# A change to a kernel

A Trainium2 kernel in raw Bass. Each change is traced through the code before it is run; then its result is given, and at the end why.

## The inputs

From the reference program:

~~~python
D_MODEL = 1024
BATCH = 1
SEQ = 256
DEPTH = 1
HEAD_DIM = 64
NSA_HEADS = 8
NSA_KV_GROUPS = 2
NSA_HPG = NSA_HEADS // NSA_KV_GROUPS
NSA_WIDTH = NSA_HEADS * HEAD_DIM
NSA_KV_COLS = NSA_KV_GROUPS * HEAD_DIM
FOX_HEADS = 8
FOX_WIDTH = FOX_HEADS * HEAD_DIM
CMP_BLOCK = 32
CMP_STRIDE = 16
CMP_HIDDEN = 256
SEL_BLOCK = 64
SEL_TOPN = 16
SEL_Q_BLOCK = 32
WINDOW = 512
Q_BLOCK = 128
N_EXPERTS = 32
TOP_K = 4
D_FF = D_MODEL
SWIGLU_LIMIT = 7.0
SWIGLU_ALPHA = 1.702
RMS_EPS = 1e-6
NEG_INF = -1e30
FORCED_SCORE = 1e9
S1 = NSA_WIDTH
S2 = S1 + 6 * NSA_KV_COLS
S3 = S2 + 3 * NSA_HEADS
S4 = S3 + 3 * FOX_WIDTH
S5 = S4 + FOX_HEADS
D_IN = S5 + 2 * D_MODEL
kernel_name = 'hybrid_nsa_fox_moe_block'
~~~

The reference program's inputs, by name, type and shape:

~~~text
x: float32 [1, 256, 1024]
g_attn: float32 [1, 1024]
w_in: float32 [1, 1024, 4896]
qn_nsa: float32 [1, 64]
kn_cmp: float32 [1, 64]
kn_sel: float32 [1, 64]
kn_win: float32 [1, 64]
pos_cmp_k: float32 [1, 32, 64]
w_ck1: float32 [1, 2048, 256]
b_ck1: float32 [1, 256]
w_ck2: float32 [1, 256, 64]
b_ck2: float32 [1, 64]
pos_cmp_v: float32 [1, 32, 64]
w_cv1: float32 [1, 2048, 256]
b_cv1: float32 [1, 256]
w_cv2: float32 [1, 256, 64]
b_cv2: float32 [1, 64]
b_nsa_gate: float32 [1, 24]
qn_fox: float32 [1, 64]
kn_fox: float32 [1, 64]
b_forget: float32 [1, 8]
w_up_nsa: float32 [1, 512, 1024]
w_up_fox: float32 [1, 512, 1024]
b_merge: float32 [1, 2048]
w_out: float32 [1, 1024, 1024]
g_mlp: float32 [1, 1024]
w_router: float32 [1, 1024, 32]
b_router: float32 [1, 32]
w_e_gate: float32 [1, 32, 1024, 1024]
b_e_gate: float32 [1, 32, 1024]
w_e_up: float32 [1, 32, 1024, 1024]
b_e_up: float32 [1, 32, 1024]
w_e_down: float32 [1, 32, 1024, 1024]
b_e_down: float32 [1, 32, 1024]
~~~

## The kernel

This version passes the check below. Parts that the changes do not touch are left out, as marked.

~~~python
import itertools
from contextlib import ExitStack
import concourse.bass as bass
from concourse import mybir
ALU = mybir.AluOpType
ACT = mybir.ActivationFunctionType
F32 = mybir.dt.float32
F32R = mybir.dt.float32r
I32 = mybir.dt.int32
AX = mybir.AxisListType
P = 128
T = 256
NT = T // P
# ... lines 14 to 16 left out
DE = DH + 1
# ... lines 18 to 20 left out
NC = 16
CMP_BLOCK, CMP_STRIDE = 32, 16
E = 32
C = 64
ROUNDS = T // C
# ... lines 26 to 34 left out
STEPS = 4
SLOPES = [2.0 ** (-8.0 * (h + 1) / HN) for h in range(HN)]
# ... lines 37 to 42 left out
def build(nc, a, out):
    with ExitStack() as ctx:
        def sb(name, shape, dt=F32):
            return ctx.enter_context(nc.sbuf_tensor(name, shape, dt))
        def sem(name):
            return ctx.enter_context(nc.semaphore(name))
        banks = [ctx.enter_context(nc.psum_tensor(f"bank{i}", [P, 512], F32)) for i in range(4)]
        bank45 = ctx.enter_context(nc.psum_tensor("bank45", [P, 2, 512], F32))
        bank67 = ctx.enter_context(nc.psum_tensor("bank67", [P, 2, 512], F32))
        PJ = [banks[0], banks[1]]
        S = [banks[2], banks[3]]
        TB = [bank45[:, 0, :], bank45[:, 1, :]]
        OB = [bank67[:, 0, :], bank67[:, 1, :]]
        LAST_BANKS = [[[banks[2], banks[3]], TB], [OB, [banks[0], banks[1]]]]
        LAST_DOWN = [banks[1], banks[0]]
        POOL_ADDS = [(0, 1, 1), (1, 0, 1)]
        PROJ = [bank67[:, 0, :], bank67[:, 1, :], banks[2], banks[3]] + [banks[0], banks[1]] * 4
        LIFT = [banks[0], banks[1], banks[2], banks[3], bank67[:, 0, :], bank67[:, 1, :], banks[0], banks[1]]
        FIRST_BANKS = [banks[2], banks[0], bank67[:, 0, :], bank45[:, 0, :]]
        LOGITS = [banks[0], banks[2]]
        LAST_TURN = [TB[0], banks[2]]
        with ExitStack() as parts:
            w_hi, w_lo = (parts.enter_context(nc.sbuf_tensor(n, [P, KD, 512], F32R)) for n in ("w_hi", "w_lo"))
            hT_hi, hT_lo = (parts.enter_context(nc.sbuf_tensor(n, [P, KD, T], F32R)) for n in ("hT_hi", "hT_lo"))
        ring = sb("ring", [P, EX_SLOTS, 4096])
        with ExitStack() as parts:
            xT_hi, xT_lo = (parts.enter_context(nc.sbuf_tensor(n, [P, KD, T], F32R)) for n in ("xT_hi", "xT_lo"))
        spare = sb("spare", [P, 2, 4096])
        x = sb("x", [P, NT, D])
        with ExitStack() as parts:
            oT_hi = parts.enter_context(nc.sbuf_tensor("oT_hi", [P, 4, 2, T], F32R))
        xn = sb("xn", [P, NT, D])
        rows = ring[:, 7, :]
        with ExitStack() as parts:
            oT_lo = parts.enter_context(nc.sbuf_tensor("oT_lo", [P, 4, 2, T], F32R))
# ... lines 78 to 88 stand in the diff
        scaled = sb("scaled", [P, 21])
        w_c2 = late[:, 1024:1280].rearrange("p (v c n) -> p v c n", v=2, c=2)
        w_r = sb("w_r", [P, KD, E])
        ident = sb("ident", [P, P])
        causal = sb("causal", [P, T])
        upto = sb("upto", [P, P])
        before = upto
# ... lines 96 to 99 left out
        slot_no = sb("slot_no", [P, C])
        t_pos = sb("t_pos", [P, NT])
        small = sb("small", [P, 760])
        route = heads[:, 5632:5632 + (ROUNDS * E + 2 * STEPS) * 4]
# ... lines 104 to 106 left out
        e_sel = sb("e_sel", [P, 2, 2 * C], F32R)
# ... lines 108 to 126 left out
        mergeT = late[:, :].rearrange("p (c t) -> p c t", t=T)
        def feat(off, n):
            return heads[0:DE, off:off + n * T].rearrange("p (h t) -> p h t", t=T)
        qT = heads[:, 0:1024].rearrange("p (i t) -> p i t", t=T)
        ksT, kwT = heads[:, 1024:1280], heads[:, 1280:1536]
        fqT, fkT = feat(3072, HF), feat(5120, HF)
        yT_hi, yT_lo = hT_hi, hT_lo
        def hb(off, n=512):
            return heads[:, off:off + n]
# ... lines 136 to 142 stand in the diff
        b_down = heads[0:E, 6176:7200]
        bias_hi = oT_hi[:, 0:2].rearrange("p a b t -> p (a b t)").rearrange("p (m n) -> p m n", m=2)
        sq = [work[:, 512 * i:512 * i + 512] for i in range(2)]
        blk = [work[:, 1024 + 512 * i:1536 + 512 * i].rearrange("p (m g i) -> p m g i", m=16, g=G) for i in range(2)]
        sm = [work[:, 384 * i:384 * i + 384] for i in range(2)]
        pr = [work[:, 768 + 384 * i:1152 + 384 * i] for i in range(2)]
        prT = [work[:, 1536 + 384 * i:1920 + 384 * i] for i in range(2)]
        cur = [0]
        def sm_(n, shape=None, **kw):
            v = small[:, cur[0]:cur[0] + n]
            cur[0] += n
            assert cur[0] <= 760
            return v.rearrange(shape, **kw) if shape else v
        ss = sm_(2); rr = sm_(2); minus_half = sm_(8)
        ssq = sm_(8); rrq = sm_(8)
        gates = sm_(64, "p (t n) -> p t n", t=NT)
        gate = sm_(48, "p (t n) -> p t n", t=NT)
        fa = sm_(16, "p (t h) -> p t h", t=NT); fb = sm_(16, "p (t h) -> p t h", t=NT)
        nmx = sm_(4, "p (b t) -> p b t", t=NT)
        sums = sm_(48, "p (n t) -> p n t", t=NT)
        inv_sum = sm_(4, "p (u t) -> p u t", t=NT)
        csum = sm_(16); ck_ss = sm_(2); ck_r = sm_(2)
        lg = sm_(64, "p (t e) -> p t e", t=NT); top8 = sm_(16, "p (t e) -> p t e", t=NT)
        above = sm_(64, "p (t e) -> p t e", t=NT)
        tot = sm_(8)
        b_router = sm_(E)
# ... lines 169 to 174 stand in the diff
        hid_a, hid_b = late[:, 3200:3328], late[:, 3328:3456]
        ck64 = late[0:NC, 3456:3456 + G * DH]
        ck_sq = late[0:NC, 3600:3728]
        vc16 = late[0:NC, 3728:3856]
# ... lines 179 to 181 left out
        cp = work[:, 1024:1280]
        cpT = work[:, 1280:1536].rearrange("p (t q) -> p t q", t=NT)
        tmp_up = work[:, 0:T]
        equal = work[:, 256:320].rearrange("p (t e) -> p t e", t=NT)
        count = work[:, 320:384].rearrange("p (t e) -> p t e", t=NT)
        chosen = work[:, 384:448].rearrange("p (t e) -> p t e", t=NT)
# ... lines 188 to 195 stand in the diff
        x_in = [sem(f"x_in{t}") for t in range(NT)]
        vec_in, small_in, ebias_in, bdown_in, out_sent = map(sem, (
            "vec_in", "small_in", "ebias_in", "bdown_in", "out_sent"))
        gain_rows_in, w_c2_in, w_r_in = map(sem, ("gain_rows_in", "w_c2_in", "w_r_in"))
# ... lines 200 to 238 left out
        hotw_made, hotw_turned, hotT_made = sem("hotw_made"), sem("hotw_turned"), sem("hotT_made")
        half_done = {m: sem(f"expert_{m}_half_done") for m in ("gate", "up", "down")}
        mat_done = {m: sem(f"expert_{m}_done") for m in ("gate", "up", "down")}
        g_made, sig_made, up_read, eh_made, eh_turned, ehT_made = map(sem, (
# ... lines 243 to 248 stand in the diff
        spread_copied, pool_added = sem("last_spread_copied"), sem("last_added_by_pool")
        def gain_of(r):
            return vcol[:, r:r + 1]
        WIDE = [([q_tok[:, t, i] for t in range(NT)], qT[:, i, :], scaled[:, 16 + i:17 + i]) for i in range(4)] \
            + [([k[:, t] for t in range(NT)], kT, gain_of(row)) for k, kT, row in ((ks_tok, ksT, R_KS), (kw_tok, kwT, R_KW))]
        N_WIDE = len(WIDE)
        UNITS = [(fk_tok, fkT, 2 * i, gain_of(R_KF)) for i in range(4)] \
# ... lines 256 to 263 left out
        block = ctx.enter_context(nc.Block())
# ... lines 265 to 345 left out
        def ex_place(m, h, u, first=False):
# ... lines 347 to 358 left out
        def _(sp):
# ... lines 360 to 425 left out
            def load_spares():
                for h in range(2):
                    if h == 0:
                        sp.wait_ge(proj_done, 12)
                    sp.dma_start(spare[:, h, :], source("gate", h, E - STEPS)).then_inc(spare_in[h], 16)
# ... lines 431 to 436 left out
            def expert_body(base, u, last=False, body=BODY):
# ... lines 438 to 446 left out
                for i, (m, h, back) in enumerate(body):
# ... lines 448 to 450 left out
                    first = isinstance(it, int) and it == 1
# ... lines 452 to 498 left out
            total = sp.value_load(total_i[0:1, 0:1], min_val=E, max_val=ROUNDS * E)
            last_step = sp.value_load(total_i[0:1, 1:2], min_val=E - 1, max_val=ROUNDS * E - 1)
            more = sp.value_load(total_i[0:1, 2:3], min_val=0, max_val=ROUNDS * E - E)
            last_base = sp.snap(sp.to_reg(more + (E - STEPS)), min_val=E - STEPS, max_val=ROUNDS * E - STEPS)
# ... lines 503 to 510 left out
            sp.wait_ge(half_done["gate"], total)
            load_quarters(1)
            xo = x[:, :, :].rearrange("p t (h c n) -> p t h c n", h=2, c=2)
            for c in range(2):
                for t in range(NT):
                    done = [[(w in POOL_ADDS) for w in itertools.product(range(2), range(NT), range(2))
                             if w <= (c, t, 1)].count(by) for by in (False, True)]
                    sp.wait_ge(last_added, done[0])
                    if done[1]:
                        sp.wait_ge(pool_added, done[1])
                    dst = out[0, P * t:P * t + P, :].rearrange("p (h c n) -> p h c n", h=2, c=2)
                    sp.dma_start(dst[:, :, c, :], xo[:, t, :, c, :]).then_inc(out_sent, 16)
            sp.wait_ge(out_sent, 64)
        @block.gpsimd
        def _(pool):
# ... lines 526 to 585 left out
            for i, (c, t, h) in enumerate(POOL_ADDS):
                o = 512 * h + 256 * c
                pool.wait_ge(spread_copied, i + 1)
                nc.gpsimd.tensor_tensor(x[:, t, o:o + 256], x[:, t, o:o + 256], by_pool[i], ALU.add).then_inc(pool_added, 1)
        @block.scalar
        def _(act):
# ... lines 592 to 600 left out
            def keep_high(j):
                parts, names = split_piece(j)
# ... lines 603 to 607 left out
            def keep_high_tile(t, j):
                act.wait_ge(hT_made, 2 * t + j + 1)
                k, q = slice(4 * j, 4 * j + 4), slice(P * t, P * t + P)
                nc.scalar.activation(xT_hi[:, k, q], hT[:, k, q], ACT.Copy).then_inc(hT_hi_made, 1)
            def keep_high_lead(k):
                act.wait_ge(kv_in[(0, 1, 2, 2, 3, 3)[k]], 16)
                nc.scalar.activation(w_hi[:, k, :], view["kv"][:, k, :], ACT.Copy).then_inc(hi_made, 1)
# ... lines 615 to 628 left out
            def keep_high_normed(i):
                act.wait_ge(h_scaled, i + 1)
                ks = slice(2 * i, 2 * i + 2)
                nc.scalar.activation(hT_hi[:, ks, :], hT[:, ks, :], ACT.Copy).then_inc(hn_hi_made, 1)
            def two(ap):
                return ap.unsqueeze(2).to_broadcast([P, G, 2, DH])
            def keep_unit_a(n):
                act.wait_ge(turned, n + 1)
                if n < N_WIDE:
                    _, dst, gain = WIDE[n]
                    ins = nc.scalar.activation(dst, TB[0][:, 0:T], ACT.Copy, scale=gain)
                else:
                    _, dst, h0, gain = UNITS[n - N_WIDE]
                    ins = nc.scalar.activation(dst[:, h0:h0 + 2, :], TB[0][0:DE, :].rearrange("p (h t) -> p h t", h=2), ACT.Copy,
                                               scale=gain[0:DE, :])
# ... lines 644 to 656 left out
            for i in range(12):
# ... lines 658 to 671 left out
                if b == 0:
# ... lines 673 to 676 left out
                    nc.scalar.activation(sq[i % 2][:, 0:P], ps[:, 256:384], ACT.Square, scale=r).then_inc(proj_read_a, 1)
                elif b == 1:
                    nc.scalar.activation(vw[:, t], ps[:, 128:256].rearrange("p (g d) -> p g d", g=G), ACT.Copy, scale=r)
                    nc.scalar.activation(sq[i % 2][:, 0:P], ps[:, 0:128], ACT.Square, scale=r).then_inc(proj_read_a, 1)
                    if t == 1:
                        act.wait_ge(gates_kept, 2)
                        nc.scalar.activation(gate[:, :, :], gates[:, :, 0:24], ACT.Tanh, scale=0.5).then_inc(gates_tanh, 1)
                        nc.scalar.activation(fa[:, :, :], gates[:, :, 24:32], ACT.Abs).then_inc(f_abs, 1)
                        act.wait_ge(f_abs, 1)
                        nc.scalar.activation(fb[:, :, :], fa[:, :, :], ACT.Exp, scale=-1.0).then_inc(f_exp, 1)
                        act.wait_ge(f_exp, 1)
                        nc.scalar.activation(fa[:, :, :], fb[:, :, :], ACT.Ln, bias=1.0).then_inc(f_ln, 1)
                elif b == 5:
                    nc.scalar.activation(fv[:, t], ps[:, :].rearrange("p (h d) -> p h d", h=HF), ACT.Copy, scale=r).then_inc(proj_read_a, 1)
                else:
                    nc.scalar.activation(sq[i % 2], ps[:, :], ACT.Square, scale=r).then_inc(proj_read_a, 1)
                if i == 7:
                    act.wait_ge(hid_in, 1)
                    nc.scalar.activation(hid_b, hid_b, ACT.Tanh, scale=0.7978845608028654).then_inc(hid_tanh, 1)
# ... lines 696 to 716 left out
            def keep_high_o(mix):
                act.wait_ge(o_done, mix + 1)
                for j in range(2):
                    nc.scalar.activation(oT_hi[:, OT_PLACE[2 * mix + j]], OB[j].rearrange("p (k t) -> p k t", k=2),
                                         ACT.Copy).then_inc(oT_hi_made, 1)
            for i in range(PAIRS):
                if i == 9:
                    keep_high_o(0)
                for u in range(2):
                    m = 2 * i + u
                    act.wait_ge(s_max, m + 1)
                    nc.scalar.activation(sm[u][:, 0:P], sm[u][:, 0:P], ACT.Exp, scale=-1.0, bias=nmx[:, u, 0:1],
                                         accum_out=sums[:, m, 0:1])
                    nc.scalar.activation(sm[u][:, P:384], sm[u][:, P:384], ACT.Exp, scale=-1.0, bias=nmx[:, u, 1:2],
# ... lines 731 to 736 left out
            for c in range(KD):
# ... lines 738 to 740 left out
                nc.scalar.activation(yT_hi[:, c, :], LIFT[c][:, 0:T], ACT.Copy).then_inc(yT_hi_made, 1)
            for kk in range(4, KD):
                act.wait_ge(out_used, kk - 3)
                keep_high(OUT + kk)
                if kk == 5:
                    act.wait_ge(ebias_in, 16 * 8)
                    nc.scalar.activation(bias_hi, e_bias[:, :, :], ACT.Copy).then_inc(bias_hi_made, 1)
# ... lines 748 to 750 left out
            for t in range(NT):
                act.wait_ge(inv_made, N_INV - NT + t + 1)
                last = nc.scalar.activation(xn[:, t, :].rearrange("q (h k p) -> q h p k", h=2, p=P),
                                            x[:, t, :].rearrange("q (h p k) -> q h p k", h=2, p=P),
                                            ACT.Copy, scale=rr[:, t:t + 1])
# ... lines 756 to 776 stand in the diff
            total = act.value_load(total_i[0:1, 0:1], min_val=E, max_val=ROUNDS * E)
            for u in range(1, STEPS):
                expert(u, False)
            more = act.value_load(total_i[0:1, 2:3], min_val=0, max_val=ROUNDS * E - E)
            last_base = act.snap(act.to_reg(more + (E - STEPS)), min_val=E - STEPS, max_val=ROUNDS * E - STEPS)
            with act.Fori(STEPS, last_base, STEPS) as base:
                for u in range(STEPS):
# ... lines 784 to 792 stand in the diff
        @block.vector
        def _(dve):
            n = [0]
            def step(ins):
# ... lines 797 to 800 left out
            def row_mean(t):
                dve.wait_ge(squared, t + 1)
                nc.vector.tensor_scalar(rr[:, t:t + 1], ss[:, t:t + 1], 1.0 / D, EPS, ALU.mult, ALU.add).then_inc(mean_made, 1)
# ... lines 804 to 813 left out
            def keep_low_tile(t, js=(0, 1)):
                q = slice(P * t, P * t + P)
                for j in js:
                    ks = slice(4 * j, 4 * j + 4)
                    dve.wait_ge(hT_made, 2 * t + j + 1)
                    dve.wait_ge(hT_hi_made, 2 * t + j + 1)
                    nc.vector.tensor_tensor(xT_lo[:, ks, q], hT[:, ks, q], xT_hi[:, ks, q], ALU.subtract).then_inc(hT_lo_made, 1)
# ... lines 821 to 838 left out
            def keep_low_normed(i):
                dve.wait_ge(hn_hi_made, i + 1)
                ks = slice(2 * i, 2 * i + 2)
                nc.vector.tensor_tensor(hT_lo[:, ks, :], hT[:, ks, :], hT_hi[:, ks, :], ALU.subtract).then_inc(hn_lo_made, 1)
# ... lines 843 to 847 left out
            def head_mean(i, n_heads):
# ... lines 849 to 851 left out
                nc.vector.tensor_scalar(rrq[:, 0:n_heads], ssq[:, 0:n_heads], 1.0 / DH, EPS, ALU.mult, ALU.add).then_inc(mean_made, 1)
# ... lines 853 to 858 left out
            def keep_gates(t):
                dve.wait_ge(proj_read_a, 3 + t)
                nc.vector.scalar_tensor_tensor(out=gates[:, t], in0=PROJ[2 + t][:, 256:288], scalar=rr[:, t:t + 1], in1=b_gate,
                                               op0=ALU.mult, op1=ALU.add).then_inc(gates_kept, 1)
# ... lines 863 to 875 left out
            def make_blocks(v):
                dve.wait_ge(kv_turned, v + 1)
                tb = TB[v].rearrange("p (g t) -> p g t", g=G)
                for par in range(2):
                    lo = 64 * par
                    for half in range(2):
# ... lines 882 to 885 left out
                        dst = blk[v][lo:lo + 64, 8 * half:8 * half + 8, :, 0:NC - 1].rearrange("p m g i -> p g i m")
# ... lines 887 to 898 left out
            nc.vector.tensor_tensor(fb[:, :, :], fa[:, :, :], gates[:, :, 24:32], ALU.subtract).then_inc(f_neg, 1)
# ... lines 900 to 936 left out
            def keep_unit(n):
                dve.wait_ge(turned, n + 1)
                if n < N_WIDE:
                    _, dst, gain = WIDE[n]
                    ins = nc.vector.tensor_scalar(dst, TB[1][:, 0:T], gain, None, ALU.mult)
                else:
                    _, dst, h0, gain = UNITS[n - N_WIDE]
# ... lines 944 to 950 left out
            nc.vector.scalar_tensor_tensor(out=hflat, in0=hid_b, scalar=1.0, in1=hid_a, op0=ALU.add, op1=ALU.mult).then_inc(hid_made, 1)
            head_scale(7, 0, HF, fk_tok[:, 1, :, 0:DH])
            dve.wait_ge(f_summed, 1)
            nc.vector.tensor_tensor(before[:, :], upto[:, :], ident[:, :], ALU.subtract).then_inc(order_made, 1)
# ... lines 955 to 967 left out
            nc.vector.tensor_scalar(ck_r[0:NC, :], ck_ss[0:NC, :], 1.0 / DH, EPS, ALU.mult, ALU.add).then_inc(mean_made, 1)
# ... lines 969 to 999 left out
            nc.vector.tensor_tensor(c3, c3, col(csum, NC), ALU.subtract).then_inc(cs_max, 1)
# ... lines 1001 to 1013 left out
            nc.vector.tensor_copy(cpT, S[1][:, 0:T].rearrange("p (t q) -> p t q", t=NT)).then_inc(cpT_made, 1)
            keep_unit(11)
            keep_unit(13)
            def row_max(i, u):
                m = 2 * i + u
                mask, scale = causal, (-SLOPES[(i % 4) + 4 * u] if i < 8 else -1.0)
# ... lines 1020 to 1024 left out
                nc.vector.tensor_tensor_reduce(sm[u][:, P:384], S[u][:, P:384], mask[:, :], scale, -NEG * 2,
                                               ALU.add, ALU.min, nmx[:, u, 1:2]).then_inc(s_max, 1)
# ... lines 1027 to 1042 left out
            def keep_low_o(mix):
                for j in range(2):
                    dve.wait_ge(oT_hi_made, 2 * mix + j + 1)
                    i = OT_PLACE[2 * mix + j]
                    nc.vector.tensor_tensor(oT_lo[:, i], OB[j].rearrange("p (k t) -> p k t", k=2),
                                            oT_hi[:, i], ALU.subtract).then_inc(oT_lo_made, 1)
# ... lines 1049 to 1063 left out
            def keep_low_y(c):
                dve.wait_ge(yT_hi_made, c + 1)
                nc.vector.tensor_tensor(yT_lo[:, c, :], LIFT[c][:, 0:T], yT_hi[:, c, :], ALU.subtract).then_inc(yT_lo_made, 1)
            dve.wait_ge(merge_made, 16)
            for c in range(KD):
# ... lines 1069 to 1072 left out
                nc.vector.tensor_tensor(nsa, tmp_up, nsa, ALU.add).then_inc(y_made, 1)
# ... lines 1074 to 1089 left out
            for m in range(2):
                nc.vector.scalar_tensor_tensor(out=bias_parts[:, m, :], in0=bias_hi[:, m, :], scalar=less_hi[:, 0:1],
                                               in1=e_bias[:, m, :], op0=ALU.mult, op1=ALU.add).then_inc(bias_made, 1)
# ... lines 1093 to 1098 left out
            def mean_of(t):
                nc.vector.tensor_scalar(rr[:, t:t + 1], ss[:, t:t + 1], 1.0 / D, EPS, ALU.mult, ALU.add).then_inc(mean_made, 1)
# ... lines 1101 to 1116 left out
            def choose(t):
# ... lines 1118 to 1128 left out
                nc.vector.tensor_tensor(chosen[:, t, :], above[:, t, :], count[:, t, :], ALU.add).then_inc(sel_made, 1)
            def place(t):
# ... lines 1131 to 1133 left out
                nc.vector.scalar_tensor_tensor(out=hot[:, t, :, :], in0=slot_no[:, :].unsqueeze(1).to_broadcast([P, 2, C]), scalar=1.0,
                                               in1=above[:, t, 0:2].unsqueeze(2).to_broadcast([P, 2, C]),
                                               op0=ALU.add, op1=ALU.is_equal).then_inc(hot_made, 1)
            def keep_first(half):
                for i in range(2):
                    dve.wait_ge(first_gathered, 2 * half + i + 1)
                    c = 4 * half + 2 * i
                    nc.vector.tensor_tensor((ex_lead[0], ex_tail)[half][:, 2 * i:2 * i + 2, :],
                                            FIRST_BANKS[2 * half + i][:, 0:2 * P].rearrange("p (k s) -> p k s", k=2),
                                            col(gain_m[:, c:c + 2], 2 * C), ALU.mult).then_inc(first_rows, 1)
# ... lines 1144 to 1150 left out
            nc.vector.tensor_tensor(lg[:, :, :], logits, top8[:, :, 0:1].to_broadcast([P, NT, E]), ALU.subtract).then_inc(lg_moved, 1)
# ... lines 1152 to 1162 left out
            for t in range(NT):
                last = nc.vector.tensor_tensor(rt[:, :, :, t], above[:, t, :].unsqueeze(1).to_broadcast([P, ROUNDS, E]),
                                               col(round_off[:, :], E), ALU.add)
# ... lines 1166 to 1170 left out
            step(nc.vector.tensor_reduce(tot[:, 0:1], S[1][:, 0:E], AX.X, ALU.max))
            step(nc.vector.tensor_scalar(tot[:, 1:2], tot[:, 0:1], float(C), None, ALU.is_gt))
            for r in range(2, ROUNDS):
                step(nc.vector.scalar_tensor_tensor(out=tot[:, 1:2], in0=tot[:, 0:1], scalar=float(C * r), in1=tot[:, 1:2],
                                                    op0=ALU.is_gt, op1=ALU.add))
            step(nc.vector.tensor_scalar(tot[:, 2:3], tot[:, 1:2], float(E), float(E), ALU.mult, ALU.add))
            nc.vector.tensor_scalar(tot[:, 3:4], tot[:, 2:3], -1.0, None, ALU.add)
            step(nc.vector.tensor_scalar(tot[:, 4:5], tot[:, 2:3], -float(E), None, ALU.add))
            nc.vector.tensor_copy(total_i[:, :], tot[0:1, 2:5]).then_inc(route_made, 1)
            def expert(it, u, first, ends=False):
# ... lines 1181 to 1188 left out
                if not first:
                    keep_hT(it)
                if not first and not ends:
                    keep_x(it, u)
                if u % 2 == 0:
                    for t in range(NT):
                        for i in range(2):
                            j = 4 * (2 + i) + t
# ... lines 1197 to 1209 stand in the diff
                    add_rows(it - 1)
                dve.wait_ge(mat_done["up"], it + 1)
                if ends:
                    dve.wait_ge(sig_made, it + 1)
                    for i in range(2):
                        rows_g, rows_s, up = (w.rearrange("q (p k) -> q p k", k=4)[:, :, 2 * i:2 * i + 2]
                                              for w in (e_g, e_sig, banks[2][:, :]))
                        step(nc.vector.tensor_scalar(up, up, LIMIT, -LIMIT, ALU.min, ALU.max))
                        step(nc.vector.scalar_tensor_tensor(out=rows_g, in0=up, scalar=1.0, in1=rows_g, op0=ALU.add, op1=ALU.mult))
                        nc.vector.tensor_tensor(e_h.rearrange("q (k p) -> q p k", k=4)[:, :, 2 * i:2 * i + 2], rows_g, rows_s,
                                                ALU.mult).then_inc(eh_made, 1)
                    return
                nc.vector.tensor_scalar(banks[2][:, :], banks[2][:, :], LIMIT, -LIMIT, ALU.min, ALU.max).then_inc(up_read, 1)
                dve.wait_ge(up_read, it + 1)
                dve.wait_ge(g_made, it + 1)
                dve.wait_ge(sig_made, it + 1)
                chain(nc.vector.scalar_tensor_tensor(out=e_g, in0=banks[2][:, :], scalar=1.0, in1=e_g, op0=ALU.add, op1=ALU.mult))
# ... lines 1227 to 1232 stand in the diff
            def next_sel(it, u):
                e1 = (it + 1) & (E - 1)
                sel = sel_cols[:, :, e1:e1 + 1] if isinstance(e1, int) else sel_cols[:, :, bass.ds(e1, 1)]
                dve.wait_ge(half_done["up"], it)
                nc.vector.tensor_copy(e_sel[:, (u + 1) % 2, :].rearrange("p (h s) -> p h s", h=2),
                                      sel.to_broadcast([P, 2, C])).then_inc(sel_ready, 1)
            def keep_x(i, u):
                if u % 2 == 0:
                    dst, c = ex_tail, 4
                else:
                    dst, c = ex_lead[((u + 1) // 2) % 2], 0
                dve.wait_ge(gathered, i)
                nc.vector.tensor_tensor(dst, banks[0][:, :].rearrange("p (k s) -> p k s", s=2 * C),
                                        col(gain_m[:, c:c + 4], 2 * C), ALU.mult).then_inc(ex_made, 1)
            def add_rows(i):
                for j in range(4):
                    t, h = j // 2, j % 2
                    dve.wait_ge(spread_done, i * 4 + j + 1)
                    ins = nc.vector.tensor_tensor(x[:, t, 512 * h:512 * h + 512], x[:, t, 512 * h:512 * h + 512],
                                                  bank67[:, j % 2, :], ALU.add)
                    ins.then_inc(added if t == 0 else rows_added, 1)
            dve.wait_ge(comb_turned, 1)
            nc.vector.tensor_copy(combT, OB[1][0:E, 0:T].rearrange("p (t q) -> p t q", t=NT)).then_inc(combT_made, 1)
            expert(0, 0, True)
            dve.wait_ge(route_made, 1)
            total = dve.value_load(total_i[0:1, 0:1], min_val=E, max_val=ROUNDS * E)
            for u in range(1, STEPS):
                expert(u, u, False)
            more = dve.value_load(total_i[0:1, 2:3], min_val=0, max_val=ROUNDS * E - E)
            last_base = dve.snap(dve.to_reg(more + (E - STEPS)), min_val=E - STEPS, max_val=ROUNDS * E - STEPS)
            with dve.Fori(STEPS, last_base, STEPS) as base:
                for u in range(STEPS):
# ... lines 1265 to 1275 stand in the diff
                    for h in range(2):
                        if (c, t, h) in POOL_ADDS:
                            continue
                        dve.wait_ge(last_spread, 2 * NT * c + 2 * t + h + 1)
                        o = 512 * h + 256 * c
                        nc.vector.tensor_tensor(x[:, t, o:o + 256], x[:, t, o:o + 256], LAST_BANKS[c][t][h][:, 256 * c:256 * c + 256],
                                                ALU.add).then_inc(last_added, 1)
        @block.tensor
        def _(pe):
# ... lines 1285 to 1302 left out
            def project(i, name, n, between={}):
# ... lines 1304 to 1308 left out
                b, q = i // 2, slice(P * t, P * t + P)
# ... lines 1310 to 1329 left out
            def turn_heads(n):
# ... lines 1331 to 1335 left out
                else:
                    src, dst, h0, gain = UNITS[n - N_WIDE]
# ... lines 1338 to 1392 left out
            mm(OB[1][:, 0:T], ones[:, :], diag_r.rearrange("p t q -> p (t q)"), start=True, stop=True).then_inc(r_spread, 1)
# ... lines 1394 to 1487 left out
            def scores(i):
                if i < 8:
# ... lines 1490 to 1494 left out
                    for u in range(2):
                        mm(S[u][:, P:384], qT[rows_of(u), i % 4, P:T], kT[rows_of(u), :], start=True, stop=True).then_inc(s_done, 1)
                    return
                for u in range(2):
# ... lines 1499 to 1501 left out
                    mm(S[u][:, P:384], fqT[:, h, P:T], fkT[:, h, :], start=True, stop=True).then_inc(s_done, 1)
# ... lines 1503 to 1658 left out
            def product(m, h, bank, lhs, it, base, u, first=False, in_last=False, place=None):
                place = ex_place(m, h, u, first) if place is None else place
# ... lines 1661 to 1663 left out
                else:
                    s, nth = EX_ORDER[place % EX_SLOTS], place // EX_SLOTS + 1 - (left_out(place) if in_last else 0)
                    pe.wait_ge(ring_in[s], n_in[s] + 16 * nth + base * (16 * fills // STEPS))
                    w = ring[:, s, :].rearrange("p (k n) -> p k n", k=4)
                if h == 0 and m != "down" and not (first and m == "gate"):
                    pe.wait_ge(sel_ready, it + 1)
                    mm(bank[:, :], e_sel[:, u % 2, :], bias_parts[:, (m == "up") * 1, :], start=True, stop=False)
                for k in range(4):
                    kk = 4 * h + k
                    if not first and isinstance(base, int) and k == 2 and place - EX_SLOTS in range(len(second_in)):
                        pe.wait_ge(second_in[place - EX_SLOTS], 16)
                    if first and m == "gate":
                        pe.wait_ge(first_rows, kk // 2 + 1)
                    kept = in_last and u == STEPS - 1 and (m, kk) == ("up", KD - 1)
                    if kept:
                        pe.wait_ge(kept_in, 32)
                    for half in range(2):
                        last = mm(bank[C * half:C * half + C, :], lhs(kk), kept_row[half] if kept else w[:, k, 512 * half:512 * half + 512],
                                  start=(kk == 0 and m == "down"), stop=(kk == KD - 1))
                    if first and k == 1 and (m, h) != ("up", 1):
                        last.then_inc(quarter_done, 1)
                last.then_inc((half_done, mat_done)[h][m], 1)
            def scatter(i, t, biases=False):
                if biases and t == 0:
# ... lines 1688 to 1694 stand in the diff
                for h in range(2):
                    if t == 1:
# ... lines 1697 to 1703 stand in the diff
            def h_of(kk):
                return e_hT[:, kk % 4, kk // 4, :]
            def turn_hot(done):
                pe.wait_ge(hotw_made, done)
                for t in range(NT):
                    last = nc.tensor.transpose(bank45[:, 1, P * t:P * t + P], hotw[:, t, :, :].rearrange("p u s -> p (u s)"), ident[:, :])
                last.then_inc(hotw_turned, 1)
            def turn_h(done):
                pe.wait_ge(eh_made, done)
                for k in range(4):
                    last = nc.tensor.transpose(bank45[:, 0, P * k:P * k + P], e_h[:, P * k:P * k + P], ident[:, :])
                last.then_inc(eh_turned, 1)
            def first_expert():
                product("gate", 0, banks[1], x_of(0), 0, 0, 0, True)
                product("up", 0, banks[2], x_of(0), 0, 0, 0, True)
                gather_first(1)
                product("gate", 1, banks[1], x_of(0), 0, 0, 0, True)
                turn_weights()
                product("up", 1, banks[2], x_of(0), 0, 0, 0, True)
            def expert(base, u, in_last=False):
# ... lines 1724 to 1727 left out
                product("gate", 0, banks[1], x_of(u), it, base, u, False, in_last)
# ... lines 1729 to 1735 left out
                product("down", 0, banks[3], h_of, it - 1, base, u - 1, False, in_last)
                product("down", 1, banks[3], h_of, it - 1, base, u - 1, False, in_last)
# ... lines 1738 to 1754 left out
            total = pe.value_load(total_i[0:1, 0:1], min_val=E, max_val=ROUNDS * E)
# ... lines 1756 to 1759 left out
            last_base = pe.snap(pe.to_reg(more + (E - STEPS)), min_val=E - STEPS, max_val=ROUNDS * E - STEPS)
# ... lines 1761 to 1777 left out
            pe.wait_ge(hotT_made, it)
# ... lines 1779 to 1781 left out
            for i in range(2):
                pe.wait_ge(eh_made, total + i)
                for k in range(2 * i, 2 * i + 2):
                    last = nc.tensor.transpose(LAST_TURN[i][:, P * k:P * k + P], e_h[:, P * k:P * k + P], ident[:, :])
# ... lines 1786 to 1788 left out
            for h in range(2):
                place = ex_place("down", h, STEPS - 1)
                s, nth = EX_ORDER[place % EX_SLOTS], place // EX_SLOTS + 1 - left_out(place)
                w_last.append((s, n_in[s] + 16 * nth + last_base * (16 * fills // STEPS)))
            def last_product(h, k, c):
                w = ring[:, w_last[h][0], :].rearrange("p (k n) -> p k n", k=4)
                for half in range(2):
                    o = 512 * half + 256 * c
                    last = mm(LAST_DOWN[c][C * half:C * half + C, 256 * c:256 * c + 256], last_hT[:, k, h, :], w[:, k, o:o + 256],
                              start=(h == 0 and k == 0), stop=(h == 1 and k == 3))
                return last
            for h in range(2):
                pe.wait_ge(ring_in[w_last[h][0]], w_last[h][1])
                if h == 0:
                    pe.wait_ge(ehT_made, total + 1)
# ... lines 1804 to 1814 left out
                if h == 0:
                    scatter(it - 1, 0)
            pe.wait_ge(hotT_made, total)
            for c in range(2):
# ... lines 1819 to 1828 stand in the diff
        'w_e_down', 'b_e_down']
def kernel(**inputs):
    import numpy as _np
    import concourse.bacc as _bacc
# ... lines 1833 to 1844 left out
~~~

## The check

Each version is built for the chip and then run in the instruction-level simulator with its race detector on. The run must end, and the outputs must be finite and agree with the reference within bounds. A version can fail by a data race, a semaphore race, a deadlock, NaN or inf, wrong values, a read of memory that it has not written, or a refusal by the build. The simulator fills memory that was never written with NaN and refuses most reads of bytes that still belong to an earlier tile. The race detector takes semaphore waits and drains, with what follows from them, as order. Queue order serves between TensorE's matmuls and transposes, except in the row-tile case below; on another engine it does not order a compute instruction's write after an earlier compute instruction's read, whatever the distance. It also counts as data races, when nothing orders them, two engines on one PSUM bank and 32-partition quadrant, reads included; two matmuls from different row tiles of one tiling mode into one bank and quadrant; and two Pool instructions in which different Q7 cores both read or both write the same 16 partitions, the cores being counted from each operand's start partition. A wait on an engine's compute instruction covers its earlier compute instructions. Most reads of SBUF or PSUM bytes last written under another tensor's name are refused, padding included.

## Change 1, to the kernel above

~~~diff
--- before.py
+++ after.py
@@ -78,11 +78,17 @@
         with ExitStack() as parts:
             parts.enter_context(nc.sbuf_tensor("expert_rows", [P, 1536], F32))
             bias_parts = parts.enter_context(nc.sbuf_tensor("bias_parts", [P, 2, 512], F32R))
+            parts.enter_context(nc.sbuf_tensor("expert_values", [P, 2048], F32))
+            y_hi = parts.enter_context(nc.sbuf_tensor("y_hi", [P, 512], F32R))
         OT_PLACE = (0, 3, 1, 2)
         heads = sb("heads", [P, 7200])
         hT = heads[:, 4096:6144].rearrange("p (k t) -> p k t", t=T)
         e_bias = heads[:, 2048:3072].rearrange("p (m n) -> p m n", m=2)
         late = ring[:, 6, :]
+        with ExitStack() as parts:
+            y_lo = parts.enter_context(nc.sbuf_tensor("y_lo", [P, 512], F32R))
+            parts.enter_context(nc.sbuf_tensor("hot_rows", [P, 384], F32))
+            hotT, last_hotT = (parts.enter_context(nc.sbuf_tensor(n, [P, NT, P], F32R)) for n in ("hotT", "last_hotT"))
         work = sb("work", [P, 2304])
         vrow = rows[0:R_ALL, 3712:3712 + P]
         vcol = sb("vcol", [P, R_ALL])
@@ -136,7 +142,7 @@
         hflat_x = heads[:, 0:2048]
         ex_lead = [hflat_x[:, 512 * i:512 * i + 512].rearrange("p (k s) -> p k s", s=2 * C) for i in range(2)]
         ex_tail = hflat_x[:, 1024:1536].rearrange("p (k s) -> p k s", s=2 * C)
-        e_g, e_sig, kept_0, e_h, e_y = (hb(2560 + 512 * i) for i in range(5))
+        e_g, e_sig, kept_0, e_h = (hb(2560 + 512 * i) for i in range(4))
         kept_row = [kept_0, work[:, 1792:2304]]
         last_hT = hb(0).rearrange("p (k h s) -> p k h s", h=2, s=C)
         e_hT = hb(5120).rearrange("p (k h s) -> p k h s", h=2, s=C)
@@ -169,6 +175,7 @@
         now = sm_(16)
         slopes = sm_(HN)
         b_gate = sm_(32)
+        slot_w = sm_(2)
         diag_r = work[:, 2048:2304].rearrange("p (t q) -> p t q", t=NT)
         assert cur[0] <= 760
         hid = late[:, 3072:3200].rearrange("p (v c n) -> p v c n", v=2, c=2)
@@ -188,8 +195,6 @@
         comb = work[:, 448:512].rearrange("p (t e) -> p t e", t=NT)
         hot = work[:, 1536:1792].rearrange("p (t u s) -> p t u s", t=NT, u=2)
         hotw = work[:, 640:896].rearrange("p (t u s) -> p t u s", t=NT, u=2)
-        hotT = work[:, 896:1152].rearrange("p (t q) -> p t q", t=NT)
-        last_hotT = work[:, 1152:1408].rearrange("p (t q) -> p t q", t=NT)
         by_pool = [hb(2560 + 256 * i, 256) for i in range(2)]
         combT = work[0:E, 1152:1408].rearrange("p (t q) -> p t q", t=NT)
         logits = work[:, 1472:1536].rearrange("p (t e) -> p t e", t=NT)
@@ -243,6 +248,7 @@
             "g_made", "sig_made", "up_read", "eh_made", "eh_turned", "ehT_made"))
         y_kept, spread_done, added, rows_added = map(sem, (
             "y_kept", "spread_done", "added", "rows_added"))
+        y_lo_made, slot_w_made = sem("y_lo_made"), sem("slot_weights_made")
         last_in = [sem(f"last_down_{h}_second_half_in") for h in range(2)]
         last_down, last_spread, last_added = sem("last_down_half"), sem("last_spread"), sem("last_added")
         kept_in = sem("kept_row_in")
@@ -756,21 +762,16 @@
             last.then_inc(xn_ready, 1)
             act.wait_ge(lg_moved, 1)
             nc.scalar.activation(lg[:, :, :], lg[:, :, :], ACT.Exp).then_inc(lg_exp, 1)
-            def keep_hot(done, dst=hotT):
-                act.wait_ge(hotw_turned, done)
-                nc.scalar.activation(dst, bank45[:, 1, 0:T].rearrange("p (t q) -> p t q", t=NT), ACT.Copy).then_inc(hotT_made, 1)
             def keep_y(done):
+                act.wait_ge(slot_w_made, done)
                 act.wait_ge(mat_done["down"], done)
-                nc.scalar.activation(e_y, banks[3][:, :], ACT.Copy).then_inc(y_kept, 1)
+                nc.scalar.activation(y_hi[:, :], banks[3][:, :], ACT.Copy, scale=slot_w[:, 0:1]).then_inc(y_kept, 1)
             def expert(it, first, ends=False):
-                if not first:
-                    keep_hot(it)
-                    if not ends:
-                        keep_y(it)
+                if not first and not ends:
+                    keep_y(it)
                 act.wait_ge(g_made, it + 1)
                 nc.scalar.activation(e_sig, e_g, ACT.Sigmoid, scale=SWISH).then_inc(sig_made, 1)
                 if ends:
-                    keep_hot(total, last_hotT)
                     keep_y(it)
             expert(0, True)
             act.wait_ge(route_made, 1)
@@ -784,9 +785,11 @@
                     expert(base + u, False)
             for u in range(STEPS):
                 expert(last_base + u, False, u == STEPS - 1)
+            act.wait_ge(slot_w_made, total)
             for c in range(2):
                 act.wait_ge(last_down, c + 1)
-                nc.scalar.activation(e_y[:, 256 * c:256 * c + 256], LAST_DOWN[c][:, 256 * c:256 * c + 256], ACT.Copy).then_inc(y_kept, 1)
+                cols = slice(256 * c, 256 * c + 256)
+                nc.scalar.activation(y_hi[:, cols], LAST_DOWN[c][:, cols], ACT.Copy, scale=slot_w[:, 1:2]).then_inc(y_kept, 1)
             for i, (c, t, h) in enumerate(POOL_ADDS):
                 act.wait_ge(last_spread, 2 * NT * c + 2 * t + h + 1)
                 nc.scalar.activation(by_pool[i], LAST_BANKS[c][t][h][:, 256 * c:256 * c + 256], ACT.Copy).then_inc(spread_copied, 1)
@@ -1197,13 +1200,14 @@
                             last = nc.vector.tensor_scalar(hot[:, t, i, :], slot_no[:, :], now[:, j:j + 1], None, ALU.is_equal)
                         last.then_inc(hot_made, 1)
                 if not first:
-                    dve.wait_ge(hotw_turned, it)
+                    keep_hot(it, hotT, 0)
                 for t in range(NT):
                     last = nc.vector.tensor_scalar(hotw[:, t, :, :], slot_no[:, :].unsqueeze(1).to_broadcast([P, 2, C]),
                                                    now[:, t:t + 1], now[:, 2 + t:3 + t], ALU.is_equal, ALU.mult)
                 last.then_inc(hotw_made, 1)
                 if not first and not ends:
                     next_sel(it, u)
+                    keep_y_low(it)
                 dve.wait_ge(mat_done["gate"], it + 1)
                 nc.vector.tensor_scalar(e_g, banks[1][:, :], LIMIT, None, ALU.min).then_inc(g_made, 1)
                 if not first and not ends:
@@ -1227,6 +1231,15 @@
                 nc.vector.tensor_tensor(e_h.rearrange("q (k p) -> q p k", k=4), e_g.rearrange("q (p k) -> q p k", k=4),
                                         e_sig.rearrange("q (p k) -> q p k", k=4), ALU.mult).then_inc(eh_made, 1)
                 assert k[0] == CHAIN
+            def keep_hot(done, dst, i):
+                dve.wait_ge(hotw_turned, done)
+                nc.vector.tensor_reduce(slot_w[:, i:i + 1], bank45[:, 1, 0:T], AX.X, ALU.add).then_inc(slot_w_made, 1)
+                nc.vector.tensor_scalar(dst[:, :, :], bank45[:, 1, 0:T].rearrange("p (t q) -> p t q", t=NT), 0.0, None,
+                                        ALU.is_gt).then_inc(hotT_made, 1)
+            def keep_y_low(done):
+                dve.wait_ge(y_kept, done)
+                nc.vector.scalar_tensor_tensor(out=y_lo[:, :], in0=banks[3][:, :], scalar=slot_w[:, 0:1], in1=y_hi[:, :],
+                                               op0=ALU.mult, op1=ALU.subtract).then_inc(y_lo_made, 1)
             def keep_hT(done):
                 dve.wait_ge(eh_turned, done)
                 nc.vector.tensor_copy(e_hT, bank45[:, 0, :].rearrange("p (k h s) -> p k h s", h=2, s=C)).then_inc(ehT_made, 1)
@@ -1265,11 +1278,18 @@
                     expert(base + u, u, False)
             for u in range(STEPS):
                 expert(last_base + u, u, False, u == STEPS - 1)
+            keep_hot(total, last_hotT, 1)
             for i in range(2):
                 dve.wait_ge(eh_turned, total + i)
                 nc.vector.tensor_copy(last_hT[:, 2 * i:2 * i + 2], LAST_TURN[i][:, 256 * i:256 * i + 256].rearrange(
                     "p (k h s) -> p k h s", h=2, s=C)).then_inc(ehT_made, 1)
+            keep_y_low(last_base + (STEPS - 1))
             add_rows(last_base + (STEPS - 2))
+            for c in range(2):
+                dve.wait_ge(y_kept, total + c)
+                cols = slice(256 * c, 256 * c + 256)
+                nc.vector.scalar_tensor_tensor(out=y_lo[:, cols], in0=LAST_DOWN[c][:, cols], scalar=slot_w[:, 1:2], in1=y_hi[:, cols],
+                                               op0=ALU.mult, op1=ALU.subtract).then_inc(y_lo_made, 1)
             dve.wait_ge(rows_added, (last_base + (STEPS - 1)) * 2)
             for c in range(2):
                 for t in range(NT):
@@ -1688,7 +1708,7 @@
                     pe.wait_ge(combT_made, 1)
                     pe.wait_ge(bdown_in, 16)
                 if t == 0:
-                    pe.wait_ge(y_kept, i + 1)
+                    pe.wait_ge(y_lo_made, i + 1)
                     pe.wait_ge(hotT_made, i + 1)
                     if not (isinstance(i, int) and i == 0):
                         pe.wait_ge(rows_added, i * 2)
@@ -1697,7 +1717,10 @@
                         pe.wait_ge(added, i * 2 + h + 1)
                     if biases:
                         mm(bank67[:, h, :], combT[:, t, :], b_down[:, 512 * h:512 * h + 512], start=True, stop=False)
-                    mm(bank67[:, h, :], hotT[C * h:C * h + C, t, :], e_y[C * h:C * h + C, :], start=not biases, stop=True).then_inc(spread_done, 1)
+                for h in range(2):
+                    mm(bank67[:, h, :], hotT[C * h:C * h + C, t, :], y_hi[C * h:C * h + C, :], start=not biases, stop=False)
+                for h in range(2):
+                    mm(bank67[:, h, :], hotT[C * h:C * h + C, t, :], y_lo[C * h:C * h + C, :], start=False, stop=True).then_inc(spread_done, 1)
             def x_of(u):
                 c = C * (u % 2)
                 return lambda kk: (ex_lead[(u // 2) % 2][:, kk, c:c + C] if kk < 4 else ex_tail[:, kk - 4, c:c + C])
@@ -1819,10 +1842,15 @@
                 pe.wait_ge(y_kept, total + c)
                 if c == 1:
                     pe.wait_ge(rows_added, last_step + last_step)
+                cols = slice(256 * c, 256 * c + 256)
                 for t in range(NT):
                     for h in range(2):
-                        mm(LAST_BANKS[c][t][h][:, 256 * c:256 * c + 256], last_hotT[C * h:C * h + C, t, :], e_y[C * h:C * h + C, 256 * c:256 * c + 256],
-                           start=True, stop=True).then_inc(last_spread, 1)
+                        mm(LAST_BANKS[c][t][h][:, cols], last_hotT[C * h:C * h + C, t, :], y_hi[C * h:C * h + C, cols], start=True, stop=False)
+                    if t == 0:
+                        pe.wait_ge(y_lo_made, total + c)
+                    for h in range(2):
+                        mm(LAST_BANKS[c][t][h][:, cols], last_hotT[C * h:C * h + C, t, :], y_lo[C * h:C * h + C, cols],
+                           start=False, stop=True).then_inc(last_spread, 1)
 _INS = ['x', 'g_attn', 'w_in', 'qn_nsa', 'kn_cmp', 'kn_sel', 'kn_win', 'pos_cmp_k', 'w_ck1', 'b_ck1', 'w_ck2', 'b_ck2',
         'pos_cmp_v', 'w_cv1', 'b_cv1', 'w_cv2', 'b_cv2', 'b_nsa_gate', 'qn_fox', 'kn_fox', 'b_forget', 'w_up_nsa',
         'w_up_fox', 'b_merge', 'w_out', 'g_mlp', 'w_router', 'b_router', 'w_e_gate', 'b_e_gate', 'w_e_up', 'b_e_up',
~~~

### Trace

1. The diff, in order.
- Aliases: `expert_values` [P,2048], then `y_hi` [P,512] F32R under `heads`; `y_lo`, `hot_rows`, `hotT`, `last_hotT` under `work`.
- `e_y` dropped, `slot_w = sm_(2)` added, the old `work` views of `hotT` removed.
- Two semaphores: `y_lo_made`, `slot_w_made`.
- ACT loses `keep_hot`; `keep_y` scales by `slot_w` into `y_hi`, in the tail as well.
- DVE gains `keep_hot` (bank45 half 1) and `keep_y_low` (banks[3]), with tail calls on banks[1] and banks[0].
- PE `scatter` and the last spread run a hi and a lo matmul per bank.

2. Offsets. Under `heads`: 1536 + 1024 + 2048 = 4608, so `y_hi` covers 4608:5120, exactly the old `e_y`, below `e_hT` at 5120 and above `e_h` (4096:4608). Under `work`: `y_lo` 0:512, filler 512:896, `hotT` 896:1152, `last_hotT` 1152:1408, equal to the old views. `hotw` (640:896) sits in the filler and keeps its own name `work`. The printed `small` allocations sum to 488, then 490 with `slot_w`, under 760. No footprint grows.

3. Does anyone read those bytes under the wrong name? `y_lo` covers `tmp_up`, `equal`, `count`, `chosen` and `comb`. Its first write is in DVE `expert(1)`, after DVE waited on `comb_turned` and `route_made`; no printed line reads them later. `combT` shares 1152:1408 with `last_hotT`, but PE reads it only in `scatter(2)`, and DVE passes `add_rows(2)` long before the tail. Every new name is fully written, all 128 partitions, before its first read.

4. Arithmetic. `hotw` holds the weight where the slot matches, for both copies u. After the transpose, partition 64u+s has one nonzero among 256 tokens, or none. The sum is the slot weight, and `is_gt 0` gives the same one-hot as 0/1. Both halves carry the same slots, so `slot_w` per partition suits either column half of y. An unused slot gives weight 0 and a zero row. hi + lo rebuilds w·y and the 0/1 factor is exact in F32R. Values hold.

5. `hotT` and bank45 half 1. `keep_hot(it, hotT, 0)` waits `hotw_turned >= it`, then reduces and compares. Can PE still read the old `hotT`? For it=5 the reader is scatter(3), and DVE finished `add_rows(3)` in expert 4 with `spread_done` up to 16. For the ending expert, it=total-1, the reader is scatter(total-3), which `add_rows(total-3)` covered. The next `turn_hot` waits `hotw_made`, incremented by a later DVE instruction than both bank reads. `hotT_made` still rises once per expert: total-1 in the loop, then total by `last_hotT`. This holds.

6. `slot_w` hazards. ACT reads column 0 after `slot_w_made >= it`. DVE overwrites it in expert it+1, after `keep_y_low(it)` waited `y_kept >= it`, so ACT's read is over. DVE's own read of `slot_w` as a pointer scalar needs more than queue order, since the Trainium skill (VectorE page) warns of stale same-engine reads; the chain DVE `slot_w_made` → ACT → `y_kept` → DVE supplies the wait. The tail uses column 1, reached by `act.wait_ge(slot_w_made, total)` and then `y_kept >= total`.

7. banks[3] and `y_hi`. ACT reads the bank, then DVE after `y_kept`: ordered, so no two-engine collision. PE next writes banks[3] in a down product that follows `scatter`, which now waits `y_lo_made >= i+1`. `y_hi` is rewritten by ACT after `slot_w_made >= it`, later than `keep_y_low(it-1)` on DVE, and after `mat_done["down"] >= it`, whose product stands behind scatter(it-2), since DVE's `add_rows(it-2)` in expert it-1 requires that scatter. `y_lo` is rewritten after that same `add_rows`. Closed.

8. Does `keep_y_low(it)` before `g_made` form a cycle? For it=1 it needs down(0), which needs `ehT_made >= 1`, given by `keep_hT(1)` earlier on DVE. ACT runs `keep_y(1)` before waiting on `g_made >= 2`. `next_sel` precedes the new wait. The printed PE order has gate half 0, hidden lines, then both down halves; the hidden lines are not seen, but banks[0], `hot`, `ex` rows and `sel` are all served earlier on DVE. No printed cycle.

9. Scatter. Order is now hi h0, hi h1, lo h0, lo h1, in banks bank67[0] and bank67[1]. Each bank keeps its own row half (0:64 or 64:128), so the 64-row tiles never share a bank. Bias matmuls stay first with `start=True`; hi then has start=False, lo accumulates. Without biases hi starts the group. `spread_done` still counts four per expert. At t=1 both `added` waits precede the hi and lo matmuls; DVE meets them from the two t=0 spreads. PE mixing F32 and F32R in one group already happens with `bias_parts` and weights.

10. Tail on DVE. `keep_hot(total, last_hotT, 1)` needs `hotw_turned >= total`. Formerly ACT needed it before `keep_y(total-1)`, and scatter(total-2) waited on that, so PE turns the weights before that scatter. Whether it precedes the wait on `ehT_made >= total+1` is in hidden lines; `pe.wait_ge(hotT_made, it)` stands ahead of the `eh_made` turns, which suits a turn there. Then `keep_y_low(total-1)`: `last_base + 3 = total-1`, and ACT has done `keep_y(total-1)`. PE scatter(total-2) waits `y_lo_made >= total-1`, matching the count.

11. Tail halves. For c=0 `y_kept` and `y_lo_made` reach total; for c=1 total+1, matching waits `total + c`. LAST_DOWN is banks[1], then banks[0]. The spread for c=1, t=1 writes banks[0] and banks[1], over columns DVE reads in banks[0]; `y_lo_made >= total+1`, waited at t=0, closes it. At c=0, t=0 the hi matmuls before that wait touch banks[2] and banks[3], the latter released by scatter(total-2). c=1, t=0 touches bank67, released by `rows_added`. ACT's tail overwrite of `y_hi` follows `last_down`; the old `e_y` reuse rested on the same order behind scatter(total-2), and that scatter now also follows DVE's read of `y_hi`.

12. Legality. The DVE ops have one PSUM tensor input each, any second tensor input in SBUF and outputs in SBUF; none runs on Pool. `last_spread` counts by h order stay 1 to 8.

13. Weighing. No certain fault appears. The riskiest new access is DVE's read of banks[0] in the c=1 low part, against the spread into banks[0], closed by `pe.wait_ge(y_lo_made, total + c)` at t == 0. What remains is the unseen place of the last weight turn. The forecast is a pass.

Verdict before the run: it passes the check (chance of passing: 82 in 100).

### Result

The version passed the check. It also gave the right result on a Trainium2 chip.

## Why change 1 passed

A near version failed with a data race:

~~~text
PsumBankConflict: PSUM bank conflict (core 0): PE WRITE(bank0) and the earlier DVE READ(bank0) both use PSUM bank 0, partitions 0-31, and nothing orders them: the earlier instruction is DVE instruction #1064 and engine PE is only synchronized with DVE instructions through #1063.
[cut]
~~~

From that version to this one:

~~~diff
--- before.py
+++ after.py
@@ -1847,6 +1847,6 @@
                     for h in range(2):
                         mm(LAST_BANKS[c][t][h][:, cols], last_hotT[C * h:C * h + C, t, :], y_hi[C * h:C * h + C, cols], start=True, stop=False)
-                pe.wait_ge(y_lo_made, total + c)
-                for t in range(NT):
+                    if t == 0:
+                        pe.wait_ge(y_lo_made, total + c)
                     for h in range(2):
                         mm(LAST_BANKS[c][t][h][:, cols], last_hotT[C * h:C * h + C, t, :], y_lo[C * h:C * h + C, cols],
~~~

The easiest place to break is the last spread. The change makes DVE read the down product straight from PSUM: `in0=LAST_DOWN[c][:, cols]`, and `LAST_DOWN = [banks[1], banks[0]]`, so c=1 reads banks[0]. `LAST_BANKS[1][1]` is `[banks[0], banks[1]]`, so the c=1, t=1 spread writes that same bank on all 128 partitions. `y_kept >= total + 1` orders only ACT's read, because DVE reads after that increment.

`pe.wait_ge(y_lo_made, total + c)` orders DVE's read. Under `if t == 0` it follows the t=0 hi matmuls, which go to bank67, and precedes every t=1 matmul. The near version issued the hi matmuls of both t first and waited afterwards. Its message names PE WRITE(bank0) against DVE READ #1064, with PE synchronized only through #1063. The message does not name the source lines, but the two versions differ only in where PE waits on `y_lo_made` and in the order of the last spread's hi and lo matmuls, and the `y_lo` instruction that reads banks[0] is the c=1 one.

The deciding rule is one engine per bank and quadrant at a time, stated by the check and by the Trainium skill's PSUM page. Disjoint columns would not help.

In `scatter`, `pe.wait_ge(y_lo_made, i + 1)` does the same for banks[3]. The 0/1 `hotT` with the weight in `slot_w` keeps the product the same up to rounding.

The trace in hindsight. The forecast was right. Step 11 decided it: it named DVE's read of banks[0], the t=1 writes to banks[0] and banks[1], and the wait at t == 0 as what closes them. Step 8 leaned on hidden PE lines between the gate and down products, and step 10 on the unseen place of the last weight turn. Step 2's sum of 488 also takes HN as 8, on a line left out. The completed run settles the deadlock doubts of steps 8 and 10, and the chip result separately supports the values of step 4.

To carry over. When a second engine starts reading a PSUM bank that the matmul engine later reuses, check that the matmul engine's waits cover that new reader as well as the old one before its first write into the same bank and quadrant, including writes to other columns and the early half of a split accumulation.
